# A change to a kernel

A Trainium2 kernel in raw Bass. Each change is traced through the code before it is run; then its result is given, and at the end why.

## The inputs

From the reference program:

~~~python
D_MODEL = 1024
BATCH = 1
SEQ = 1024
DEPTH = 1
GRID_W = 64
HEAD_DIM = 64
RW_HEADS = 4
RW_WIDTH = RW_HEADS * HEAD_DIM
RW_DECAY_RANK = 32
RW_ICLR_RANK = 32
RW_GATE_RANK = 64
RW_GN_EPS = 64e-5
NA_HEADS = 4
NA_WIDTH = NA_HEADS * HEAD_DIM
NA_WIN_ROWS = 8
NA_WIN_COLS = 16
MLA_HEADS = 8
MLA_Q_RANK = 256
MLA_KV_RANK = 128
MLA_NOPE_DIM = 64
MLA_ROPE_DIM = 32
MLA_V_DIM = 64
MLA_WIDTH = MLA_HEADS * MLA_V_DIM
ROPE_THETA = 10000.0
Q_BLOCK = 128
MIX_WIDTH = RW_WIDTH + NA_WIDTH + MLA_WIDTH
RW_IN = 3 * RW_WIDTH + 2 * RW_DECAY_RANK + 2 * RW_ICLR_RANK + RW_GATE_RANK
NA_IN = 3 * NA_WIDTH
MLA_IN = MLA_Q_RANK + MLA_KV_RANK + MLA_ROPE_DIM
IN_WIDTH = RW_IN + NA_IN + MLA_IN
D_FF = -(-8 * D_MODEL // (3 * 256)) * 256
DN_ALPHA = (2 * DEPTH) ** 0.25
DN_BETA = (8 * DEPTH) ** -0.25
LN_EPS = 1e-5
RMS_EPS = 1e-6
NEG_INF = -1e30
kernel_name = "hybrid_rwkv7_natten2d_mla_encoder"
~~~

The reference program's inputs, by name, type and shape:

~~~text
x: float32 [1, 1024, 1024]
ln_in_g: float32 [1024]
ln_in_b: float32 [1024]
w_in: float32 [1, 1024, 2144]
rw_mu: float32 [1, 2, 960]
rw_w0: float32 [1, 2, 256]
rw_w2: float32 [1, 2, 32, 256]
rw_a0: float32 [1, 2, 256]
rw_a2: float32 [1, 2, 32, 256]
rw_g2: float32 [1, 64, 256]
rw_k_k: float32 [1, 256]
rw_k_a: float32 [1, 256]
rw_r_k: float32 [1, 4, 64]
rw_gn_g: float32 [1, 256]
rw_gn_b: float32 [1, 256]
na_rpb: float32 [1, 4, 15, 31]
mla_q_norm_g: float32 [1, 256]
mla_w_q_b: float32 [1, 256, 768]
mla_kv_norm_g: float32 [1, 128]
mla_w_kv_b: float32 [1, 128, 1024]
w_out: float32 [1, 1024, 1024]
ln1_g: float32 [1, 1024]
ln1_b: float32 [1, 1024]
w_ffn_gate: float32 [1, 1024, 2816]
w_ffn_up: float32 [1, 1024, 2816]
w_ffn_down: float32 [1, 2816, 1024]
ln2_g: float32 [1, 1024]
ln2_b: float32 [1, 1024]
~~~

## The kernel

This version passes the check below. Parts that the changes do not touch are left out, as marked.

~~~python
from contextlib import ExitStack
import concourse.bass as bass
from concourse import mybir
F32 = mybir.dt.float32
F32R = mybir.dt.float32r
ALU = mybir.AluOpType
ACT = mybir.ActivationFunctionType
AX = mybir.AxisListType
ds = bass.ds
P = 128
T = 1024
D = 1024
NT = T // P
KT = D // P
HALF = 512
NH = T // HALF
D_FF = 2816
FT = D_FF // P
# ... lines 19 to 31 left out
PARAMS = {}
def _params():
    at = 0
    for name, n in (("ln_in_g", 8), ("ln_in_b", 8), ("mu0", 8), ("mu1", 8), ("w0", 4), ("a0", 4),
                    ("k_k", 2), ("k_a", 2), ("r_k", 2), ("gn_g", 2), ("gn_b", 2), ("qn_g", 2),
                    ("kvn_g", 1), ("ln1_g", 8), ("ln1_b", 8)):
        PARAMS[name] = (at, n)
        at += n
    return at
NPAR = _params()
# ... lines 42 to 50 stand in the diff
          9: ("S0-",), 10: ("V0",), 11: ("KR1",), 12: ("S1-",), 13: ("V1",), 14: ("tok1",), 15: ("KR0",), 16: ("R0",),
          17: ("AX1",), 18: ("AX0",)}
TOGETHER = ("G6", "D6")
def plan():
    jobs = [("A", 0, 0, 0), ("A", 1, 0, 0)]
    for i in range(NT + 1):
        for n, (kind, m) in enumerate(HOPS):
# ... lines 58 to 66 left out
LEVEL_JOBS = {kind for kind, _ in HOPS}
ACT_JOBS = [j for j in PLAN if j[0] in ("A", "G", "GT", "D", "G5", "D5", "G6", "tok", "V", "AX", "U")]
DVE_JOBS = [j for j in PLAN if j[0] in ("A", "E", "D5", "D6", "KR", "R", "S", "Y")]
DONE_AT = {j: n + 1 for n, j in enumerate(PLAN)}
ACT_AT = {j: n + 1 for n, j in enumerate(ACT_JOBS)}
# ... lines 72 to 79 left out
def bank_plan():
    banks, ring, turn = {}, 0, [0, 0]
# ... lines 82 to 85 left out
        elif kind in TOGETHER:
            banks[job] = (4 + turn[0], 6 + turn[1])
            turn = [1 - turn[0], 1 - turn[1]]
        elif kind in LEVEL_JOBS:
            banks[job] = (4 + 2 * d + turn[d],)
            turn[d] = 1 - turn[d]
        elif kind in ("A", "KR", "R"):
# ... lines 93 to 98 left out
    last, before = {}, {}
    for job in PLAN:
        before[job] = sorted({last[b] for b in banks[job] if b in last})
# ... lines 102 to 104 left out
class Chain:
    def __init__(self, eng, sem):
        self.eng, self.sem, self.base, self.n = eng, sem, 0, 0
    def add(self, ins):
        ins.then_inc(self.sem, 1)
        self.n += 1
    def wait(self):
        self.eng.wait_ge(self.sem, self.base + self.n)
# ... lines 113 to 118 left out
def hybrid_encoder(nc, a, out):
    with ExitStack() as ctx:
        def sb(name, cols, dt=F32):
            return ctx.enter_context(nc.sbuf_tensor(name, [P, cols], dt))
        def sem(name):
            return ctx.enter_context(nc.semaphore(name))
# ... lines 125 to 135 left out
        def reg(at, cols):
            return arena[:, at:at + cols]
        def rounded(name, at, cols):
            return nc.alloc_sbuf_tensor_at(name, [P, cols], F32R, offset=arena_at + 4 * at)[:, :]
        def cst(c, n=1):
            return consts[:, c * P:(c + n) * P]
        def pcol(name, i=0, rows=slice(0, P)):
            at, n = PARAMS[name]
# ... lines 144 to 173 left out
        def window(row):
            first = min(max(row - 4, 0), 8)
# ... lines 176 to 219 left out
        at = [ST0, ST0 + 10240]
# ... lines 221 to 266 left out
        w_out = [reg(at, 1024) for at in (18 * 1024, 19 * 1024, guard_at + 1792, 46 * 1024, 16 * 1024, 17 * 1024,
# ... lines 268 to 270 left out
        h1_hi = [rounded(f"h1_hi{k}", *tiles(24 + k, 1)) for k in range(KT)]
        h1_lo = [rounded(f"h1_lo{k}", *tiles(32 + k, 1)) for k in range(KT)]
        h1_tmp = [[reg(at + HALF * j, HALF) for j in range(4)] for at in (1024 * 42, MIX0)]
        def mixed_bank(t):
            return 0 if t == 2 else 4 + 2 * (t % 2)
        w_hi = [[rounded(f"w_hi{b}{n}", *tiles(40 + 4 * b + 2 * n, 1)) for n in range(2)] for b in range(2)]
        w_lo = [[rounded(f"w_lo{b}{n}", *tiles(41 + 4 * b + 2 * n, 1)) for n in range(2)] for b in range(2)]
        EARLY = 14
        def act_tile(f):
            return reg(1024 * (f + 8 if f < EARLY else f - EARLY), 1024)
        def act_at(f, hf):
# ... lines 282 to 306 stand in the diff
        def bank(b, cols=HALF, rows=slice(0, P)):
            return psum[rows, b, 0:cols]
        def two_banks(b):
            return psum[:, b:b + 2, :].rearrange("p e (q t) -> p e q t", t=P)
        bn = stats[:, 0:NT * 12].rearrange("p (t s) -> p t s", t=NT)
        mv = stats[:, 96:96 + 2 * NT].rearrange("p (t s) -> p t s", t=NT)
        sd = stats[:, 112:120]
        rs = stats[:, 120:128]
        shift2 = stats[:, 304:308]
# ... lines 316 to 354 left out
        def taken(eng, job):
            if job in ACT_AT:
                eng.wait_ge(out_a, ACT_AT[job])
            if job in DVE_AT:
                eng.wait_ge(out_v, DVE_AT[job])
        def computed(eng, job):
            eng.wait_ge(job_done, DONE_AT[job])
        gn_mean, gn_centred, gn_sq, gn_var, gn_ms, gn_sd, o_rw = (
            sem("gn_mean"), sem("gn_centred"), sem("gn_sq"), sem("gn_var"), sem("gn_ms"), sem("gn_sd"), sem("o_rw"))
        w_out_in, resid_in, rows1_in = [sem(f"w_out_in{k}") for k in range(4)], sem("resid_in"), sem("rows1_in")
        mixed, sum1, spilled1 = sem("mixed"), sem("sum1"), sem("spilled1")
        raw_in = [sem("gate_in"), sem("up_in")]
        w_hi_ready = [sem("gate_hi_ready"), sem("up_hi_ready")]
# ... lines 368 to 393 stand in the diff
        def _(sp):
            for t in range(NT):
                sp.dma_start(resid[:, t, :], a["x"][t]).then_inc(x_in[t // 2], 16)
# ... lines 397 to 438 left out
            for n, w in enumerate(("w_gate", "w_up")):
# ... lines 440 to 442 left out
            def gate_up_load(j, c):
                for n, w in enumerate(("w_gate", "w_up")):
# ... lines 445 to 449 left out
            sp.dma_start(resid_dram, reg(X0, 8192)).then_inc(spilled1, 16)
            with sp.Fori(0, (FT - 4) // 2) as j:
                for b in range(2):
# ... lines 453 to 478 stand in the diff
                load_both(f)
            both_used(HF - 2)
            for f in range(2):
                load_one(2, f)
            both_used(HF - 1)
# ... lines 484 to 496 stand in the diff
        def _(pool):
            own = Chain(pool, pool_own)
            pool.dma_start(par[:, :], a["params"]).then_inc(par_in, 16)
# ... lines 500 to 568 left out
            def own_blocks(full, compact, which, i):
                for d in range(2):
                    pool.wait_ge(xt_ready, XTC_AT[d, 4, i])
                    rows64 = halves_of(d)[which]
                    for at in (rows64.start, rows64.start + 32):
                        rows = slice(at, at + 32)
# ... lines 575 to 586 left out
                own_blocks(X, Xcs[i % 2], 0, i)
            pool.wait_ge(rows1_in, 32)
            for t in range(NT):
                pool.wait_ge(ln_tr, 2 * KT + 8 * (t // 4 + 1))
# ... lines 591 to 610 stand in the diff
                pool.tensor_tensor(resid2[:, t], resid2[:, t], ln2_rows[1], ALU.add).then_inc(y_pool, 1)
        @block.scalar
        def _(act):
            for hf in range(2):
                act.wait_ge(var_ready, hf + 1)
                act.activation(sd[:, 4 * hf:4 * hf + 4], mv[:, 4 * hf:4 * hf + 4, 1], ACT.Sqrt).then_inc(sd_ready, 1)
            act.wait_ge(par_in, 16)
            def p_hi(j):
                act.wait_ge(w_in_ready[j % 2], 16 * (j // 2) + 16)
                act.activation(w_parts[j % 2][0], w_raw[j % 2], ACT.Copy).then_inc(p_hi_ready, 1)
            def wv_hi(n):
                act.activation(wv_part(n, 0), wv_raw[:, 2 * n:2 * n + 2, :], ACT.Copy).then_inc(wv_hi_ready, 1)
            for hf in range(2):
                def copy_even(k):
# ... lines 625 to 627 left out
                    act.activation(h_tmp[k % 4], bank(k), ACT.Identity,
                                   bias=pcol("ln_in_b", k), scale=pcol("ln_in_g", k)).then_inc(h_tmp_ready[0], 1)
                copy_even(0)
                for k in range(KT):
                    act.wait_ge(h_tmp_ready[k % 2], 4 * hf + k // 2 + 1)
                    act.activation(h_hi[k][:, hf * HALF:(hf + 1) * HALF], h_tmp[k % 4], ACT.Copy).then_inc(h_hi_ready, 1)
# ... lines 634 to 637 left out
            for j in range(NM):
                act.wait_ge(proj_done, j + 1 + NSLOT)
                act.activation(proj[:, j, 1:1 + HALF], bank(2 * (j % 2)), ACT.Copy).then_inc(evac_a, 1)
# ... lines 641 to 649 left out
            for t in range(NT):
                act.wait_ge(vproj_done, t + 1)
                act.activation(v_na[:, t, :], bank(t, 256), ACT.Copy).then_inc(v_half, 1)
# ... lines 653 to 672 left out
            for n in range(NU + 5):
# ... lines 674 to 682 left out
                if 2 <= n <= NU + 1:
# ... lines 684 to 687 left out
                    act.activation(na_et[:, u % 2], bank(2 + u % 2), ACT.Copy).then_inc(na_et_ready, 1)
# ... lines 689 to 699 left out
                if n >= 5:
# ... lines 701 to 703 left out
                    for e in range(2):
                        act.activation(mix[64 * e:64 * e + 64, 2 + hp, 64 * row:64 * row + 64],
                                       psum[0:64, 6 + b, 64 * e:64 * e + 64], ACT.Copy).then_inc(na_mixed, 1)
            def copy_queries(i, b):
                act.wait_ge(pr_q, 2 * i + (b + 1))
                act.activation(halves(q_hi[b][0:64, :]), psum[0:64, 0:2, :], ACT.Copy).then_inc(q_nope, 1)
            def copy_keys(i, b):
                act.wait_ge(pr_k, 2 * i + (b + 1))
                act.activation(halves(k_hi[b][0:64, :]), psum[0:64, 2:4, :], ACT.Copy).then_inc(k_nope, 1)
                act.wait_ge(pr_v, 2 * i + (b + 1))
                act.activation(vh[b][:, :, 0:64], psum[:, 4:6, :].rearrange("p h (t c) -> p (h t) c", c=P)[:, :, 64:128],
                               ACT.Copy).then_inc(v_ready, 1)
                act.wait_ge(q_rope, 2 * i + (b + 1))
                act.activation(q_hi[b][64:96, :], q_raw[b][64:96, :], ACT.Copy).then_inc(q_rounded, 1)
            def copy_max(i, b):
                act.wait_ge(mt_done, 2 * i + (b + 1))
                act.activation(max_row[0:NT, b, :], psum[0:NT, 4, 0:P], ACT.Copy).then_inc(mt_copied, 1)
                act.wait_ge(max_in[b], 16 * i + 16)
                act.activation(q_hi[b][96:97, :], q_raw[b][96:97, :], ACT.Copy).then_inc(max_ready, 1)
# ... lines 723 to 738 left out
            def head_exps(i, b, ahead, ahead2, with_decays=False, last=False):
# ... lines 740 to 754 left out
                act.activation(halves((last_sums if last else inv_sum)[64 * b:64 * b + 64, :]), psum[64:128, 6:8, :],
                               ACT.Copy).then_inc(sums_copied, 1)
# ... lines 757 to 771 left out
            for hp in range(2):
                act.wait_ge(gate_done, hp + 1)
                act.activation(halves(gate_o[:, hp]), psum[:, 4 + 2 * hp:6 + 2 * hp, :], ACT.Copy).then_inc(gate_ready, 1)
# ... lines 775 to 809 left out
            def weights_hi(n, b, j, c):
                act.wait_ge(raw_in[n], 32 * j + 16 * (c + 1))
                act.activation(w_hi[b][n], raw_w[n], ACT.Copy).then_inc(w_hi_ready[n], 1)
            for hf in range(2):
                act.wait_ge(var_ready, NH + hf + 1)
                act.activation(sd[:, 4 * hf:4 * hf + 4], mv[:, 4 * hf:4 * hf + 4, 1], ACT.Sqrt).then_inc(sd_ready, 1)
# ... lines 816 to 826 left out
                for k in range(KT):
                    act.wait_ge(h_tmp_ready[k % 2], KT + 4 * hf + k // 2 + 1)
                    act.activation(h1_hi[k][:, hf * HALF:(hf + 1) * HALF], h1_tmp[hf][k % 4], ACT.Copy).then_inc(h_hi_ready, 1)
# ... lines 830 to 837 left out
            def silu(dst, b, j, c):
                act.wait_ge(ff_done, 2 * j + (c + 1))
                act.activation(halves(dst), psum[:, 4 * b:4 * b + 2, :], ACT.Silu).then_inc(silu_ready, 1)
            for first, at0, times in ((0, 8192, EARLY // 2), (EARLY, 0, (FT - EARLY) // 2 - 1)):
                if first:
                    act.wait_ge(spilled1, 16)
                with act.Fori(0, times) as j:
                    for b in range(2):
# ... lines 846 to 879 stand in the diff
        @block.vector
        def _(v):
            own = Chain(v, dve)
            for hf in range(2):
                for t in range(4 * hf, 4 * hf + 4):
                    v.wait_ge(x_in[t // 2], 32)
                    for j in range(2):
                        own.add(v.bn_stats(bn[:, t, 6 * j:6 * j + 6], resid[:, t, j * HALF:(j + 1) * HALF]))
                    own.wait()
                    own.add(v.bn_aggr(mv[:, t, :], bn[:, t, :]))
                own.wait()
                v.tensor_scalar(mv[:, 4 * hf:4 * hf + 4, 1], mv[:, 4 * hf:4 * hf + 4, 1], LN_EPS, None,
                                ALU.add).then_inc(var_ready, 1)
            for hf in range(2):
                v.wait_ge(sd_ready, hf + 1)
                own.add(v.reciprocal(rs[:, 4 * hf:4 * hf + 4], sd[:, 4 * hf:4 * hf + 4]))
                own.wait()
                for t in range(4 * hf, 4 * hf + 4):
                    v.tensor_scalar(resid[:, t, :], resid[:, t, :], mv[:, t, 0:1], rs[:, t:t + 1],
                                    ALU.subtract, ALU.mult).then_inc(norm_ready, 1)
            v.wait_ge(par_in, 16)
            def p_lo(j):
                v.wait_ge(p_hi_ready, j + 1)
                v.tensor_tensor(w_parts[j % 2][1], w_raw[j % 2], w_parts[j % 2][0], ALU.subtract).then_inc(p_lo_ready, 1)
            for hf in range(2):
                for k in range(0, KT, 2):
# ... lines 906 to 908 left out
                    for j in range(k, k + 2):
                        v.wait_ge(h_hi_ready, 8 * hf + j + 1)
                        v.tensor_tensor(h_lo[j][:, hf * HALF:(hf + 1) * HALF], h_tmp[j % 4],
                                        h_hi[j][:, hf * HALF:(hf + 1) * HALF], ALU.subtract).then_inc(h_lo_ready, 1)
# ... lines 913 to 923 left out
            for j in range(NM):
                v.wait_ge(proj_done, j + 1 + NSLOT)
                v.tensor_copy(proj[:, j, 1 + HALF:1 + T], bank(2 * (j % 2) + 1)).then_inc(evac_v, 1)
# ... lines 927 to 942 left out
                if j == NM - 2:
                    for n in range(4):
                        v.wait_ge(wv_hi_ready, n + 1)
                        v.tensor_tensor(wv_part(n, 1), wv_raw[:, 2 * n:2 * n + 2, :], wv_part(n, 0),
                                        ALU.subtract).then_inc(wv_lo_ready, 1)
# ... lines 948 to 1015 left out
            for b in (1, 0):
                v.tensor_tensor(k_lo[b][64:96, :], k_raw[64:96, :], k_hi[b][64:96, :], ALU.subtract).then_inc(kpe_ready, 1)
            def head_parts(i, b, before=False):
# ... lines 1019 to 1026 left out
                v.tensor_tensor(halves(q_lo[b][0:64, :]), psum[0:64, 0:2, :], halves(q_hi[b][0:64, :]),
                                ALU.subtract).then_inc(q_split, 1)
                v.wait_ge(k_nope, 2 * i + (b + 1))
                v.tensor_tensor(halves(k_lo[b][0:64, :]), psum[0:64, 2:4, :], halves(k_hi[b][0:64, :]),
                                ALU.subtract).then_inc(k_split, 1)
# ... lines 1032 to 1034 left out
                v.tensor_tensor(q_lo[b][64:96, :], q_raw[b][64:96, :], q_hi[b][64:96, :], ALU.subtract).then_inc(q_split, 1)
# ... lines 1036 to 1133 left out
            for job in PLAN:
# ... lines 1135 to 1199 left out
                elif kind == "Y":
                    ychunk = y_out[:, :, at_chunk(d, i)]
                    v.tensor_tensor(ychunk, bank(b0, 256).rearrange("p (h t) -> p h t", h=2), ychunk, ALU.add).then_inc(out_v, 1)
# ... lines 1203 to 1227 left out
            def normalise1(hf):
# ... lines 1229 to 1231 left out
                for t in range(4 * hf, 4 * hf + 4):
                    v.tensor_scalar(resid[:, t, :], resid[:, t, :], mv[:, t, 0:1], rs[:, t:t + 1],
                                    ALU.subtract, ALU.mult).then_inc(norm_ready, 1)
            def transposed1(hf):
                for k in range(0, KT, 2):
# ... lines 1237 to 1239 left out
                    for j in range(k, k + 2):
                        v.wait_ge(h_hi_ready, 2 * KT + 8 * hf + j + 1)
                        v.tensor_tensor(h1_lo[j][:, hf * HALF:(hf + 1) * HALF], h1_tmp[hf][j % 4],
                                        h1_hi[j][:, hf * HALF:(hf + 1) * HALF], ALU.subtract).then_inc(h_lo_ready, 1)
            def weights_lo(n, b, j, c):
                v.wait_ge(w_hi_ready[n], 2 * j + (c + 1))
                v.tensor_tensor(w_lo[b][n], raw_w[n], w_hi[b][n], ALU.subtract).then_inc(w_lo_ready[n], 1)
            v.wait_ge(resid_in, 16)
            for t in range(NT):
# ... lines 1249 to 1257 left out
                if t % 4 == 3:
                    hf = t // 4
                    v.tensor_scalar(mv[:, 4 * hf:4 * hf + 4, 1], mv[:, 4 * hf:4 * hf + 4, 1], LN_EPS, None,
# ... lines 1261 to 1267 left out
            def times_up(dst, b, j, c):
                v.wait_ge(silu_ready, 2 * j + (c + 1))
                v.tensor_tensor(halves(dst), psum[:, 4 * b + 2:4 * b + 4, :], halves(dst), ALU.mult).then_inc(ff_ready, 1)
            for first, at0, times in ((0, 8192, EARLY // 2), (EARLY, 0, (FT - EARLY) // 2 - 1)):
                with v.Fori(0, times) as j:
                    for b in range(2):
# ... lines 1274 to 1298 stand in the diff
                to = resid2[:, rows, HALF * cols:HALF * cols + HALF]
                done, read = ((x_done, x_read), (y_done, y_read))[w]
                v.wait_ge(done, 4 * phase + t + 1)
                if (phase, w) in ((0, 1), (2, 0), (2, 1)):
                    before = {(0, 1): x_read, (2, 0): y_read, (2, 1): x_read}[phase, w]
                    v.wait_ge(before, 4 * (phase // 2) + t + 1)
                    ins = v.tensor_tensor(to, bank(4 * w + t), to, ALU.add)
                else:
                    ins = v.scalar_tensor_tensor(out=to, in0=to, scalar=ALPHA, in1=bank(4 * w + t), op0=ALU.mult, op1=ALU.add)
                ins.then_inc(read, 1)
            def add_products(phase):
                for w in range(2):
                    for t in range(4):
                        add_product(phase, w, t)
            def half_stats(t, j):
                own.add(v.bn_stats(bn[:, t, 6 * j:6 * j + 6], resid2[:, t, j * HALF:(j + 1) * HALF]))
            def variance2(t):
                own.wait()
                own.add(v.bn_aggr(mv[:, t, :], bn[:, t, :]))
                own.wait()
                v.tensor_scalar(mv[:, t, 1:2], mv[:, t, 1:2], LN_EPS, None, ALU.add).then_inc(var_ready, 1)
            def reciprocal2(t):
# ... lines 1321 to 1373 stand in the diff
            for hf in range(2):
                pe.wait_ge(norm_ready, 4 * hf + 4)
                for k in range(KT):
                    if hf:
# ... lines 1378 to 1383 left out
            def project(b, i, j, ahead=False):
# ... lines 1385 to 1388 left out
                for hf in range(NH):
                    cols = slice(hf * HALF, (hf + 1) * HALF)
                    if ahead:
                        pe.wait_ge(h_lo_ready, 8 * hf + 8)
                    for k in range(KT):
                        for n, (w, x) in enumerate(((w_hi_b, h_hi), (w_hi_b, h_lo), (w_lo_b, h_hi))):
# ... lines 1395 to 1443 left out
            for n in range(NU + 5):
                if n < NU:
                    row, hp, b = n // 2, n % 2, n % 2
                    first = window(row)[0]
# ... lines 1448 to 1460 left out
                if 3 <= n <= NU + 2:
                    u = n - 3
                    row, hp, b = u // 2, u % 2, u % 2
                    first = window(row)[0]
# ... lines 1465 to 1583 left out
            for job in PLAN:
# ... lines 1585 to 1600 left out
                elif kind == "KR":
                    for hp in range(2):
                        for e in range(2):
                            rows = slice(64 * e, 64 * e + 64)
                            both = prod[rows, ::3, 2 * d + hp, at_chunk(d, i)]
# ... lines 1606 to 1757 left out
            def gate_up(b, j, c, hfs=range(NH)):
                for n in range(2):
                    pe.wait_ge(w_lo_ready[n], 2 * j + (c + 1))
                    for hf in hfs:
                        cols = slice(hf * HALF, (hf + 1) * HALF)
                        for k in range(KT):
                            for i, (w, x) in enumerate(((w_hi, h1_hi), (w_hi, h1_lo), (w_lo, h1_hi))):
                                mm = pe.matmul(bank(4 * b + 2 * n + hf), w[b][n][:, P * k:P * k + P], x[k][:, cols],
                                               start=(k == 0 and i == 0), stop=(k == KT - 1 and i == 2))
                if 1 in hfs:
                    mm.then_inc(ff_done, 1)
# ... lines 1769 to 1773 left out
            gate_up(1, 0, 1)
            with pe.Fori(0, FT // 2 - 1) as j:
                for b in range(2):
                    pe.wait_ge(ff_ready, 2 * j + (b + 1))
# ... lines 1778 to 1786 stand in the diff
                phase, f, w = p
                split_done(pe, p)
                last = f == HF - 1
                for t in range(4):
                    if f == 0:
                        if phase == 0:
                            pe.wait_ge(ff_ready, FT - 1 + w)
                        else:
                            pe.wait_ge((x_read, y_read)[w], 4 * (phase - 1) + t + 1)
                    mm = down(p, t, f == 0 and phase <= w, last)
                    if last:
                        mm.then_inc((x_done, y_done)[w], 1)
                if not last:
                    mm.then_inc(product_done, 1)
            for t in range(4):
                pe.wait_ge(x_read, 9 + t)
                for f in range(HF):
                    split_done(pe, (3, f, 0))
                    mm = down((3, f, 0), t, False, f == HF - 1)
# ... lines 1806 to 1823 left out
    own = 32 * (row // 32) + np.arange(32)[None, :]
# ... lines 1825 to 1835 left out
def rope():
# ... lines 1837 to 1840 left out
    one = np.concatenate([np.concatenate([cos, cos]), np.concatenate([-sin, sin])], 0)
    return np.ascontiguousarray(np.concatenate([one, one], 0), np.float32)
def layout(x, ln_in_g, ln_in_b, w_in, rw_mu, rw_w0, rw_w2, rw_a0, rw_a2, rw_g2, rw_k_k, rw_k_a,
# ... lines 1844 to 1857 left out
    def put(name, v):
        at, n = PARAMS[name]
# ... lines 1860 to 1871 left out
    z["rows"] = np.stack([np.asarray(v).reshape(-1) for v in (ln_in_g, ln_in_b, ln1_g, ln1_b, ln2_g, ln2_b)])
    z["consts"] = tables()
    z["rope"] = rope()
    lora = np.zeros((10, P, P), f)
    for d in range(2):
        for hp in range(2):
            lora[2 * d + hp, 32 * d:32 * d + 32] = np.asarray(rw_w2)[0, d][:, hp * P:(hp + 1) * P]
            lora[4 + 2 * d + hp, 64 + 32 * d:96 + 32 * d] = np.asarray(rw_a2)[0, d][:, hp * P:(hp + 1) * P]
    for hp in range(2):
        lora[8 + hp, 0:64] = np.asarray(rw_g2)[0][:, hp * P:(hp + 1) * P]
    z["lora"] = lora.transpose(1, 0, 2)
    dc = np.clip(np.arange(64)[None, :] - np.arange(64)[:, None] + 15, 0, NDC - 1)
    z["rpb"] = np.asarray(na_rpb)[0][:, :, dc].reshape(2, 2, NDR, 64, 64).transpose(1, 3, 0, 2, 4).reshape(P, 2, NDR, 64)
    wq = np.asarray(mla_w_q_b)[0].reshape(2, P, 8, 96)
    sw = list(range(96)) + list(range(80, 96)) + list(range(64, 80))
    z["w_q"] = wq[:, :, :, sw].transpose(2, 1, 0, 3)
    z["w_kv"] = np.asarray(mla_w_kv_b)[0].reshape(P, 8, P).transpose(1, 0, 2)
# ... lines 1889 to 1895 stand in the diff
    from concourse.bass_utils import run_bass_kernel_spmd
    nc = bacc.Bacc("TRN2", target_bir_lowering=False, num_devices=1)
    arrays = layout(**inputs)
    aps = {n: nc.dram_tensor(f"in_{n}", v.shape, mybir.dt.from_np(v.dtype), kind="ExternalInput").ap()
# ... lines 1900 to 1903 left out
    return r.results[0]["out_y"].reshape(1, T, D)
~~~

## The check

Each version is built for the chip and then run in the instruction-level simulator with its race detector on. The run must end, and the outputs must be finite and agree with the reference within bounds. A version can fail by a data race, a semaphore race, a deadlock, NaN or inf, wrong values, a read of memory that it has not written, or a refusal by the build. The simulator fills memory that was never written with NaN and refuses most reads of bytes that still belong to an earlier tile. The race detector takes semaphore waits and drains, with what follows from them, as order. Queue order serves between TensorE's matmuls and transposes, except in the row-tile case below; on another engine it does not order a compute instruction's write after an earlier compute instruction's read, whatever the distance. It also counts as data races, when nothing orders them, two engines on one PSUM bank and 32-partition quadrant, reads included; two matmuls from different row tiles of one tiling mode into one bank and quadrant; and two Pool instructions in which different Q7 cores both read or both write the same 16 partitions, the cores being counted from each operand's start partition. A wait on an engine's compute instruction covers its earlier compute instructions. Most reads of SBUF or PSUM bytes last written under another tensor's name are refused, padding included.

## Change 1, to the kernel above

~~~diff
--- before.py
+++ after.py
@@ -42,9 +42,12 @@
 HF = FT // 2
 RING = [(phase, f, w) for phase in range(3) for f in range(HF) for w in range(2)]
 SPLITS = [p for r in RING for p in ([r, (3, r[1], 0)] if r[0] == 2 and r[2] else [r])]
-SPLIT_AT = {p: n + 1 for n, p in enumerate(SPLITS)}
+STEPS = list(dict.fromkeys(p[:2] for p in SPLITS))
+LEFT_AT = {p: n + 1 for n, p in enumerate(SPLITS)}
+RIGHT_AT = {p: n + 1 for n, p in enumerate(STEPS)}
 RING_AT = {p: n for n, p in enumerate(RING)}
 NSLOTS = 4
+POOL_ROWS = 2
 NDR, NDC = 15, 31
 HOPS = [(kind, m) for m in range(1, 5) for kind in ("G", "GT", "D", "E")] + [(kind, 0) for kind in ("G5", "D5", "G6", "D6")]
 BESIDE = {0: ("R1-",), 1: ("tok0-",), 2: ("U1-",), 3: ("A1+",), 4: ("U0-",), 5: ("Y1-",), 7: ("A0+",), 8: ("Y0-",),
@@ -282,25 +285,38 @@
             return 1024 * (f + 8 if f < EARLY else f - EARLY) + HALF * hf
         def act_half(f, hf):
             return reg(act_at(f, hf), HALF)
-        wd_one = [reg(1024 * n, 1024).rearrange("p (f c) -> p f c", f=2) for n in (22, 23)]
+        wd_one = [reg(1024 * n, 1024) for n in (22, 23)]
         wd_both = [reg(1024 * n, 2048).rearrange("p (d f c) -> p d f c", d=2, f=2) for n in (38, 22)]
         t4_at = 1024 * 32
-        ring_parts = [[rounded(f"ring{n}_{part}", 1024 * (40 + 2 * n) + HALF * j, HALF) for j, part in
-                       enumerate(("a_hi", "a_lo", "b_hi", "b_lo"))] for n in range(NSLOTS)]
-        last_parts = [[rounded(f"last{f}_{part}", at, HALF) for part, at in
-                       (("a_hi", act_at(f, 1)), ("a_lo", act_at(f + HF, 1)), ("b_hi", act_at(f, 0)),
-                        ("b_lo", t4_at + HALF * f))] for f in range(HF)]
         def neg_t4(f):
             return reg(t4_at + HALF * f, HALF)
-        def parts(p):
-            return last_parts[p[1]] if p[0] == 3 else ring_parts[RING_AT[p] % NSLOTS]
-        def operands(p):
+        def sum2_left(f):
+            return neg_t4(f)
+        left_ring = [[rounded(f"left{n}_{part}", 1024 * (40 + n) + HALF * j, HALF) for j, part in enumerate(("hi", "lo"))]
+                     for n in range(NSLOTS)]
+        right_ring = [[rounded(f"right{n}_{part}", 1024 * (44 + 2 * n + j), 1024) for j, part in enumerate(("hi", "lo"))]
+                      for n in range(2)]
+        left_last = [[rounded(f"left_last{f}_{part}", at, HALF) for part, at in
+                      (("hi", act_at(f, 1)), ("lo", act_at(f + HF, 1)))] for f in range(HF)]
+        right_last = [[rounded(f"right_last{f}_{part}", at, HALF) for part, at in
+                       (("hi", act_at(f, 0)), ("lo", t4_at + HALF * f))] for f in range(HF)]
+        def left_parts(p):
+            return left_last[p[1]] if p[0] == 3 else left_ring[RING_AT[p] % NSLOTS]
+        def right_parts(step):
+            return right_last[step[1]] if step[0] == 3 else right_ring[(HF * step[0] + step[1]) % 2]
+        def right_part(p, part):
             phase, f, w = p
-            one, both = wd_one[f % 2], wd_both[f % 2]
-            return {(0, 0): (act_half(f, 0), one[:, 0]), (0, 1): (act_half(f + HF, 0), one[:, 1]),
-                    (1, 0): (both[:, 1, 0], both[:, 1, 1]), (1, 1): (act_half(f, 1), both[:, 0, 0]),
-                    (2, 0): (act_half(f, 0), one[:, 0]), (2, 1): (act_half(f + HF, 0), one[:, 1]),
-                    (3, 0): (act_half(f + HF, 1), neg_t4(f))}[phase, w]
+            if phase == 3:
+                return right_last[f][part]
+            n = 1 - w if phase == 1 else w
+            return right_ring[(HF * phase + f) % 2][part][:, HALF * n:HALF * n + HALF]
+        def left_raw(p):
+            phase, f, w = p
+            return {(0, 0): act_half(f, 0), (0, 1): act_half(f + HF, 0), (1, 0): sum2_left(f), (1, 1): act_half(f, 1),
+                    (2, 0): act_half(f, 0), (2, 1): act_half(f + HF, 0), (3, 0): act_half(f + HF, 1)}[phase, w]
+        def right_raw(step):
+            phase, f = step
+            return {0: wd_one[f % 2], 1: wd_both[f % 2][:, 1].rearrange("p f c -> p (f c)"), 2: wd_one[f % 2], 3: neg_t4(f)}[phase]
         resid2 = reg(1024 * 24, 8192).rearrange("p (t c) -> p t c", t=NT)
         ln2_rows = [reg(1024 * j, 1024) for j in (38, 39)]
         psum = ctx.enter_context(nc.psum_tensor("psum", [P, 8, HALF], F32))
@@ -368,26 +384,29 @@
         w_lo_ready = [sem("gate_lo_ready"), sem("up_lo_ready")]
         wd_one_in, wd_both_in = [sem(f"wd_one_in{b}") for b in range(2)], [sem(f"wd_both_in{b}") for b in range(2)]
         ff_done, silu_ready, ff_ready = sem("ff_done"), sem("silu_ready"), sem("ff_ready")
-        a_hi_ready, b_hi_ready, a_lo_ready, b_lo_ready = (sem("a_hi_ready"), sem("b_hi_ready"), sem("a_lo_ready"),
-                                                          sem("b_lo_ready"))
-        s3_s1_ready, s2_s4_ready, t_ready = sem("s3_s1_ready"), sem("s2_s4_ready"), sem("t_ready")
-        def s_summed(eng, n, f):
-            eng.wait_ge({1: s3_s1_ready, 2: s2_s4_ready, 3: s3_s1_ready, 4: s2_s4_ready}[n], 2 * f + {1: 2, 2: 1, 3: 1, 4: 2}[n])
-        def t_summed(eng, n, f):
-            eng.wait_ge(t_ready, 3 * HF + f + 1 if n == 3 else 3 * f + {1: 1, 2: 2, 4: 3}[n])
+        left_hi_ready, right_hi_ready, left_lo_ready, right_lo_ready = (
+            sem("left_hi_ready"), sem("right_hi_ready"), sem("left_lo_ready"), sem("right_lo_ready"))
+        left_sums, right_sums = sem("left_sums"), sem("right_sums")
         product_done, x_done, y_done, x_read, y_read = (sem("product_done"), sem("x_done"), sem("y_done"), sem("x_read"),
                                                         sem("y_read"))
         resid2_in, rows2_in, rs2, norm2, y_pool, y_dve = (
             sem("resid2_in"), sem("rows2_in"), sem("rs2"), sem("norm2"), sem("y_pool"), sem("y_dve"))
         def split_done(eng, p):
-            eng.wait_ge(a_lo_ready, SPLIT_AT[p])
-            eng.wait_ge(b_lo_ready, SPLIT_AT[p])
+            eng.wait_ge(left_lo_ready, LEFT_AT[p])
+            eng.wait_ge(right_lo_ready, RIGHT_AT[p[:2]])
         def multiplied(eng, p):
             phase, f, w = p
             if f == HF - 1:
                 eng.wait_ge((x_done, y_done)[w], 4 * phase + 4)
             else:
                 eng.wait_ge(product_done, RING_AT[p] - 2 * phase + 1)
+        def left_summed(eng, f):
+            eng.wait_ge(left_sums, 4 * f + 4)
+        def right_summed(eng, step):
+            phase, f = step
+            eng.wait_ge(right_sums, {1: 3 * f + 2, 2: 3 * HF + f + 1, 3: 3 * f + 3}[phase])
+        def one_count(phase, f):
+            return 16 * ((phase // 2) * ((HF + 1 - f % 2) // 2) + f // 2 + 1)
         out_sem = sem("out_written")
         block = ctx.enter_context(nc.Block())
         @block.sync
@@ -453,26 +472,25 @@
                     gate_up_load(j, 3 + b)
             gate_up_load(0, FT - 1)
             def load_one(phase, f):
-                d = 0 if phase == 0 else 2
-                sp.dma_start(wd_one[f % 2], a["w_down"][f, :, d:d + 2, :]).then_inc(wd_one_in[f % 2], 16)
+                d = 0 if phase == 0 else 1024
+                sp.dma_start(wd_one[f % 2], a["w_down"][f, :, d:d + 1024]).then_inc(wd_one_in[f % 2], 16)
             def load_both(f):
-                sp.dma_start(wd_both[f % 2].rearrange("p d f c -> p (d f) c"), a["w_down"][f]).then_inc(wd_both_in[f % 2], 16)
+                sp.dma_start(wd_both[f % 2].rearrange("p d f c -> p (d f c)"), a["w_down"][f]).then_inc(wd_both_in[f % 2], 16)
             def both_used(f):
-                split_done(sp, (1, f, 1))
-                s_summed(sp, 4, f)
-                t_summed(sp, 4, f)
+                sp.wait_ge(right_lo_ready, RIGHT_AT[1, f])
+                right_summed(sp, (3, f))
             for f in range(2):
                 sp.wait_ge(w_lo_ready[f], FT)
                 load_one(0, f)
             sp.wait_ge(ff_done, FT)
             load_both(0)
             for f in range(2, HF):
-                split_done(sp, (0, f - 2, 1))
+                sp.wait_ge(right_lo_ready, RIGHT_AT[0, f - 2])
                 load_one(0, f)
                 if f < 2 + NT:
                     t = f - 2
                     sp.dma_start(resid2[:, t, :], resid_dram[:, 1024 * t:1024 * t + 1024]).then_inc(resid2_in, 16)
-            split_done(sp, (0, HF - 1, 1))
+            sp.wait_ge(right_lo_ready, RIGHT_AT[0, HF - 1])
             load_both(1)
             for f in range(2, HF):
                 both_used(f - 2)
@@ -484,13 +502,13 @@
             for b in range(2):
                 sp.dma_start(ln2_rows[b], a["rows"][4 + b:5 + b, :].partition_broadcast(P)).then_inc(rows2_in, 16)
             for f in range(2, HF):
-                split_done(sp, (2, f - 2, 1))
+                sp.wait_ge(right_lo_ready, RIGHT_AT[2, f - 2])
                 load_one(2, f)
-            for t in range(NT):
-                if t < 4:
+            for t in (*range(POOL_ROWS, 4), *range(POOL_ROWS), *range(4, NT)):
+                if t < POOL_ROWS:
                     sp.wait_ge(y_pool, t + 1)
                 else:
-                    sp.wait_ge(y_dve, t - 3)
+                    sp.wait_ge(y_dve, t - POOL_ROWS + 1)
                 sp.dma_start(out[t], resid2[:, t, :]).then_inc(out_sem, 16)
             sp.wait_ge(out_sem, 16 * NT)
         @block.gpsimd
@@ -591,20 +609,8 @@
                 own.add(pool.tensor_tensor(resid[:, t, :], resid[:, t, :], ln1_rows[0], ALU.mult))
                 own.wait()
                 pool.tensor_tensor(resid[:, t, :], resid[:, t, :], ln1_rows[1], ALU.add).then_inc(resid_ready, 1)
-            for f in range(HF):
-                both = wd_both[f % 2]
-                pool.wait_ge(wd_both_in[f % 2], 16 * (f // 2) + 16)
-                pool.tensor_tensor(both[:, 0, 0], both[:, 1, 0], both[:, 0, 0], ALU.subtract).then_inc(t_ready, 1)
-                t_summed(pool, 1, f)
-                pool.tensor_tensor(both[:, 1, 1], both[:, 1, 1], both[:, 0, 0], ALU.subtract).then_inc(t_ready, 1)
-                t_summed(pool, 2, f)
-                pool.tensor_tensor(neg_t4(f), both[:, 0, 1], both[:, 1, 1], ALU.subtract).then_inc(t_ready, 1)
-            for f in range(HF):
-                one = wd_one[f % 2]
-                pool.wait_ge(wd_one_in[f % 2], 16 * ((HF + 1 - f % 2) // 2 + f // 2) + 16)
-                pool.tensor_tensor(one[:, 0], one[:, 1], one[:, 0], ALU.subtract).then_inc(t_ready, 1)
             pool.wait_ge(rows2_in, 32)
-            for t in range(4):
+            for t in range(POOL_ROWS):
                 pool.wait_ge(norm2, t + 1)
                 own.add(pool.tensor_tensor(resid2[:, t], resid2[:, t], ln2_rows[0], ALU.mult))
                 own.wait()
@@ -846,34 +852,42 @@
                         silu(arena[:, ds(j * 2048 + (at0 + 1024 * b), 1024)], b, j, first + b)
                         for n in range(2):
                             weights_hi(n, b, j, first + b + 2)
-            def split_hi(p):
+            def left_hi(p):
                 phase, f, w = p
-                src_a, src_b = operands(p)
-                a_hi, a_lo, b_hi, b_lo = parts(p)
                 if phase == 3:
-                    split_done(act, (2, f, 0))
+                    act.wait_ge(left_lo_ready, LEFT_AT[1, f, 1])
                 elif RING_AT[p] >= NSLOTS:
                     multiplied(act, RING[RING_AT[p] - NSLOTS])
-                if phase in (0, 3):
-                    act.wait_ge(ff_ready, f + HF * (w or phase // 3) + 1)
+                if phase == 0:
+                    act.wait_ge(ff_ready, f + HF * w + 1)
                 else:
-                    s_summed(act, {(1, 0): 2, (1, 1): 1, (2, 0): 3, (2, 1): 4}[phase, w], f)
-                act.activation(a_hi, src_a, ACT.Copy).then_inc(a_hi_ready, 1)
-                if phase == 0 or (phase, w) == (2, 1):
-                    act.wait_ge(wd_one_in[f % 2], 16 * ((phase // 2) * ((HF + 1 - f % 2) // 2) + f // 2) + 16)
+                    left_summed(act, f)
+                act.activation(left_parts(p)[0], left_raw(p), ACT.Copy).then_inc(left_hi_ready, 1)
+            def right_hi(step):
+                phase, f = step
+                if phase == 3:
+                    act.wait_ge(left_lo_ready, LEFT_AT[2, f, 0])
+                elif RING_AT[phase, f, 1] >= NSLOTS:
+                    multiplied(act, RING[RING_AT[phase, f, 1] - NSLOTS])
+                if phase == 0:
+                    act.wait_ge(wd_one_in[f % 2], one_count(0, f))
                 else:
-                    t_summed(act, {(1, 0): 2, (1, 1): 1, (2, 0): 3, (3, 0): 4}[phase, w], f)
-                act.activation(b_hi, src_b, ACT.Copy).then_inc(b_hi_ready, 1)
+                    right_summed(act, step)
+                act.activation(right_parts(step)[0], right_raw(step), ACT.Copy).then_inc(right_hi_ready, 1)
+            def step_hi(step):
+                phase, f = step
+                left_hi((phase, f, 0))
+                if phase < 3:
+                    left_hi((phase, f, 1))
+                right_hi(step)
             silu(act_tile(FT - 2), 0, 0, FT - 2)
-            for p in SPLITS[:2]:
-                split_hi(p)
             silu(act_tile(FT - 1), 1, 0, FT - 1)
-            for p in SPLITS[2:]:
-                split_hi(p)
+            for step in STEPS:
+                step_hi(step)
             for t in range(NT):
                 act.wait_ge(var_ready, 2 * NH + t + 1)
                 act.activation(sd[:, t:t + 1], mv[:, t, 1:2], ACT.Sqrt).then_inc(sd_ready, 1)
-                if t < 4:
+                if t < POOL_ROWS:
                     act.wait_ge(rs2, t + 1)
                     act.activation(resid2[:, t], resid2[:, t], ACT.Identity, bias=shift2[:, t:t + 1],
                                    scale=rs[:, t:t + 1]).then_inc(norm2, 1)
@@ -1274,25 +1288,48 @@
                         times_up(arena[:, ds(j * 2048 + (at0 + 1024 * b), 1024)], b, j, first + b)
                         for n in range(2):
                             weights_lo(n, b, j, first + b + 2)
-            def split_lo(p):
-                src_a, src_b = operands(p)
-                a_hi, a_lo, b_hi, b_lo = parts(p)
-                v.wait_ge(a_hi_ready, SPLIT_AT[p])
-                v.tensor_tensor(a_lo, src_a, a_hi, ALU.subtract).then_inc(a_lo_ready, 1)
-                v.wait_ge(b_hi_ready, SPLIT_AT[p])
-                v.tensor_tensor(b_lo, src_b, b_hi, ALU.subtract).then_inc(b_lo_ready, 1)
-            def first_sums(f):
-                v.wait_ge(a_lo_ready, SPLIT_AT[0, f, 0])
-                v.tensor_tensor(act_half(f, 0), act_half(f, 0), act_half(f, 1), ALU.subtract).then_inc(s3_s1_ready, 1)
-                s_summed(v, 3, f)
+            def left_lo(p):
+                hi, lo = left_parts(p)
+                v.wait_ge(left_hi_ready, LEFT_AT[p])
+                v.tensor_tensor(lo, left_raw(p), hi, ALU.subtract).then_inc(left_lo_ready, 1)
+            def right_lo(step):
+                hi, lo = right_parts(step)
+                v.wait_ge(right_hi_ready, RIGHT_AT[step])
+                v.tensor_tensor(lo, right_raw(step), hi, ALU.subtract).then_inc(right_lo_ready, 1)
+            def step_lo(step):
+                phase, f = step
+                left_lo((phase, f, 0))
+                if phase < 3:
+                    left_lo((phase, f, 1))
+                right_lo(step)
+            def sums_of_left(f):
+                a11, a12, a21, a22 = act_half(f, 0), act_half(f + HF, 0), act_half(f, 1), act_half(f + HF, 1)
                 v.wait_ge(ff_ready, f + HF + 1)
-                v.tensor_tensor(act_half(f, 1), act_half(f, 1), act_half(f + HF, 1), ALU.add).then_inc(s3_s1_ready, 1)
-            def second_sums(f):
-                s2 = operands((1, f, 0))[0]
-                t_summed(v, 1, f)
-                v.tensor_tensor(s2, act_half(f + HF, 1), act_half(f, 0), ALU.subtract).then_inc(s2_s4_ready, 1)
-                s_summed(v, 2, f)
-                v.tensor_tensor(act_half(f + HF, 0), act_half(f + HF, 0), s2, ALU.subtract).then_inc(s2_s4_ready, 1)
+                v.wait_ge(left_lo_ready, LEFT_AT[0, f, 1])
+                v.tensor_tensor(a11, a11, a21, ALU.subtract).then_inc(left_sums, 1)
+                v.wait_ge(left_sums, 4 * f + 1)
+                v.tensor_tensor(a21, a21, a22, ALU.add).then_inc(left_sums, 1)
+                v.wait_ge(ff_done, FT)
+                v.tensor_tensor(sum2_left(f), a22, a11, ALU.subtract).then_inc(left_sums, 1)
+                v.wait_ge(left_sums, 4 * f + 3)
+                v.tensor_tensor(a12, a12, sum2_left(f), ALU.subtract).then_inc(left_sums, 1)
+            def sums_of_right(f):
+                both = wd_both[f % 2]
+                b11, b12, b22 = both[:, 0, 0], both[:, 1, 0], both[:, 1, 1]
+                v.wait_ge(wd_both_in[f % 2], 16 * (f // 2) + 16)
+                v.tensor_tensor(b12, b12, b11, ALU.subtract).then_inc(right_sums, 1)
+                v.wait_ge(right_sums, 3 * f + 1)
+                v.tensor_tensor(b22, b22, b12, ALU.subtract).then_inc(right_sums, 1)
+            def last_of_right(f):
+                b21, t2 = wd_both[f % 2][:, 0, 1], wd_both[f % 2][:, 1, 1]
+                v.wait_ge(left_lo_ready, LEFT_AT[1, f, 0])
+                left_summed(v, f)
+                v.wait_ge(right_sums, 3 * f + 2)
+                v.tensor_tensor(neg_t4(f), b21, t2, ALU.subtract).then_inc(right_sums, 1)
+            def difference_of_right(f):
+                b12, b22 = wd_one[f % 2][:, 0:HALF], wd_one[f % 2][:, HALF:1024]
+                v.wait_ge(wd_one_in[f % 2], one_count(2, f))
+                v.tensor_tensor(b12, b22, b12, ALU.subtract).then_inc(right_sums, 1)
             def add_product(phase, w, t):
                 rows, cols = {(0, 0): (t, 0), (0, 1): (t, 0), (1, 0): (t, 1), (1, 1): (4 + t, 1), (2, 0): (4 + t, 1),
                               (2, 1): (t, 1), (3, 0): (4 + t, 0)}[phase, w]
@@ -1321,53 +1358,58 @@
                 v.wait_ge(sd_ready, 2 * NH + t + 1)
                 own.add(v.reciprocal(rs[:, t:t + 1], sd[:, t:t + 1]))
                 own.wait()
+            def centre2(t):
+                own.add(v.scalar_tensor_tensor(out=resid2[:, t], in0=resid2[:, t], scalar=mv[:, t, 0:1],
+                                               in1=ln2_rows[0], op0=ALU.subtract, op1=ALU.mult))
+            def scale2(t):
+                reciprocal2(t)
+                v.scalar_tensor_tensor(out=resid2[:, t], in0=resid2[:, t], scalar=rs[:, t:t + 1],
+                                       in1=ln2_rows[1], op0=ALU.mult, op1=ALU.add).then_inc(y_dve, 1)
             times_up(act_tile(FT - 2), 0, 0, FT - 2)
-            for w in range(2):
-                split_lo((0, 0, w))
-            first_sums(0)
             times_up(act_tile(FT - 1), 1, 0, FT - 1)
-            for f in range(1, HF):
-                for w in range(2):
-                    split_lo((0, f, w))
-                first_sums(f)
+            for f in range(HF):
+                step_lo((0, f))
+                sums_of_left(f)
             v.wait_ge(resid2_in, 16 * NT)
+            sums_of_right(0)
             for f in range(HF):
-                second_sums(f)
-                for w in range(2):
-                    split_lo((1, f, w))
+                step_lo((1, f))
                 if f == 0:
                     add_products(0)
-                if 3 <= f < 7:
-                    v.wait_ge(y_read, f - 2)
-                    half_stats(f - 3, 0)
+                last_of_right(f)
+                if f + 1 < HF:
+                    sums_of_right(f + 1)
+            difference_of_right(0)
             for f in range(HF):
-                for w in range(2):
-                    split_lo((2, f, w))
+                step_lo((2, f))
                 if f == 0:
                     add_products(1)
-                split_lo((3, f, 0))
+                if f + 1 < HF:
+                    difference_of_right(f + 1)
+                step_lo((3, f))
             add_products(2)
             for t in range(4):
                 v.wait_ge(y_read, 9 + t)
-                half_stats(t, 1)
+                for j in range(2):
+                    half_stats(t, j)
                 variance2(t)
+            v.wait_ge(rows2_in, 32)
             for t in range(4):
-                reciprocal2(t)
-                v.tensor_scalar(shift2[:, t:t + 1], mv[:, t, 0:1], rs[:, t:t + 1], -1.0, ALU.mult, ALU.mult).then_inc(rs2, 1)
+                if t < POOL_ROWS:
+                    reciprocal2(t)
+                    v.tensor_scalar(shift2[:, t:t + 1], mv[:, t, 0:1], rs[:, t:t + 1], -1.0, ALU.mult, ALU.mult).then_inc(rs2, 1)
+                else:
+                    centre2(t)
+                    scale2(t)
             for t in range(4, NT):
                 v.wait_ge(x_read, 5 + t)
                 half_stats(t, 1)
-            v.wait_ge(rows2_in, 32)
-            for t in range(4, NT):
                 add_product(3, 0, t - 4)
                 v.wait_ge(x_read, 9 + t)
                 half_stats(t, 0)
                 variance2(t)
-                own.add(v.scalar_tensor_tensor(out=resid2[:, t], in0=resid2[:, t], scalar=mv[:, t, 0:1],
-                                               in1=ln2_rows[0], op0=ALU.subtract, op1=ALU.mult))
-                reciprocal2(t)
-                v.scalar_tensor_tensor(out=resid2[:, t], in0=resid2[:, t], scalar=rs[:, t:t + 1],
-                                       in1=ln2_rows[1], op0=ALU.mult, op1=ALU.add).then_inc(y_dve, 1)
+                centre2(t)
+                scale2(t)
         @block.tensor
         def _(pe):
             pe.wait_ge(ident_in, 16)
@@ -1778,9 +1820,9 @@
                     gate_up(b, j, b + 2)
             def down(p, t, first, last):
                 phase, f, w = p
-                a_hi, a_lo, b_hi, b_lo = parts(p)
-                for n, (x, y) in enumerate(((a_hi, b_hi), (a_hi, b_lo), (a_lo, b_hi))):
-                    mm = pe.matmul(bank(4 * w + t), x[:, t * P:(t + 1) * P], y, start=(first and n == 0),
+                hi, lo = left_parts(p)
+                for n, (x, part) in enumerate(((hi, 0), (hi, 1), (lo, 0))):
+                    mm = pe.matmul(bank(4 * w + t), x[:, t * P:(t + 1) * P], right_part(p, part), start=(first and n == 0),
                                    stop=(last and n == 2), skip_group_check=True)
                 return mm
             for p in RING:
@@ -1889,7 +1931,7 @@
     z["w_out"] = np.asarray(w_out)[0].reshape(8, P, 1024)
     z["w_gate"] = np.asarray(w_ffn_gate)[0].reshape(KT, P, FT, P).transpose(2, 1, 0, 3)
     z["w_up"] = np.asarray(w_ffn_up)[0].reshape(KT, P, FT, P).transpose(2, 1, 0, 3)
-    z["w_down"] = np.asarray(w_ffn_down)[0].reshape(2, HF, P, 2, HALF).transpose(1, 2, 3, 0, 4).reshape(HF, P, 4, HALF)
+    z["w_down"] = np.asarray(w_ffn_down)[0].reshape(2, HF, P, 2, HALF).transpose(1, 2, 3, 0, 4).reshape(HF, P, 4 * HALF)
     return {k: np.ascontiguousarray(v) for k, v in z.items()}
 def kernel(**inputs):
     import concourse.bacc as bacc
~~~

### Trace

1. The diff, in order.
 - Tables: `SPLIT_AT` becomes `LEFT_AT` (per product) and `RIGHT_AT` (per `(phase, f)` in `STEPS`); `POOL_ROWS = 2`.
 - Buffers: `wd_one` flat; `left_ring` in tiles 40..43, `right_ring` in 44..47, `left_last`, `right_last`; `sum2_left(f)` shares bytes with `neg_t4(f)`.
 - Semaphores: `left_*`, `right_*`, `left_sums`, `right_sums`, and helper waits.
 - SP: reload waits on `right_lo_ready`; output order 2, 3, 0, 1, 4..7.
 - Pool: all right-hand sums removed; two final rows instead of four.
 - ACT: `left_hi`, `right_hi`, `step_hi`, after both last `silu` calls.
 - DVE: splits, all sums, statistics and final rows 2..7.
 - PE: `down` takes `right_part`. Layout: `w_down` is flat.

2. Is the table order the issue order? `SPLITS` in phase 2 runs (2,f,0), (2,f,1), (3,f,0), so `STEPS` ends (2,0), (3,0), (2,1), (3,1)... ACT walks `STEPS`; DVE runs `step_lo((2, f))` then `step_lo((3, f))`, both lefts before the right. Counts: LEFT_AT[0,0,1]=2, LEFT_AT[1,0,0]=23, LEFT_AT[2,0,0]=45, LEFT_AT[3,0,0]=47; RIGHT_AT[1,0]=12, RIGHT_AT[2,0]=23, RIGHT_AT[3,0]=24. The DVE increments hit these numbers.

3. Does the first ring fill overwrite live gate/up weights? Tiles 40..47 held `w_hi` and `w_lo` for both buffers. ACT first runs `silu(act_tile(FT - 1), 1, 0, FT - 1)`, which waits `ff_done` >= 22, the last gate_up. PE had waited `w_lo_ready`, so the DVE reads of `w_hi` precede it too. DVE writes each lo only after the hi count. Every ring tile is free.

4. Ring reuse. Step s has right slot s % 2; `right_hi` waits `multiplied(act, RING[RING_AT[phase, f, 1] - NSLOTS])`. For (0,2): RING_AT 5, minus 4 is (0,1)... index 1 is (0,0,1), step s-2, `product_done` >= 2. For (1,1): index 25-4=21 is (0,10,1), so `y_done` >= 4. For (2,10): index 65-4=61 is (2,8,1), `product_done` >= 58. PE completes matmuls in program order, as the Trainium skill's TensorE page states, so w=0 of that step is done as well. Left slots keep the four-product distance. Lo writes follow their hi writes through the semaphore, so they inherit the same order.

5. Are the operands the right ones? The host layout is (column half, row half, 512), so columns 0, 512, 1024, 1536 are b11, b21, b12, b22. Phase 0 loads `0:1024`: A11 with b11, A12 with b21. In `sums_of_right`, T1=b12-b11 lands in b12 and T2=b22-T1 in b22. `right_part` uses `n = 1 - w` in phase 1: w=0 takes T2, w=1 takes T1, matching S2 and S1. Then neg_t4=b21-T2. Phase 2 has T3=b22-b12 at n=0 and b22 at n=1, against S3 and S4. The left sums repeat a11-a21, a21+a22, a22-S3, a12-S2. The algebra is unchanged.

6. Races in `sums_of_left`. f=0: `left_lo_ready` >= 2 puts both lo reads, and through them the ACT reads, before the writes of a11 and a12. The second sum waits `left_sums` >= 1 before writing a21; the fourth waits >= 3. f=10 uses 41, 43 and total 44. `sum2_left(f)` spans tiles 32 to 37.5, formerly `h1_lo`; `v.wait_ge(ff_done, FT)` closes the PE reads. It stays clear of `wd_both[0]` in tile 38.

7. Does `neg_t4(f)` overwrite S2 too soon? S2 is read by ACT, by `left_lo((1, f, 0))` and by the fourth left sum. `last_of_right` waits `LEFT_AT[1, f, 0]`, `left_summed(v, f)` and `right_sums` >= 3f+2. All three readers are covered, on DVE's own earlier reads too.

8. `right_sums` numbering: 1, 2 from `sums_of_right(0)`, 3 from `last_of_right(0)`, 4, 5, then 6; the last of phase 1 is 33, and differences give 34..44. `right_summed` asks 3f+2, 33+f+1 and 3f+3, which agree. Only DVE increments it.

9. In-place phase 3. `left_hi` writes over a21 after LEFT_AT[1,f,1], the last S1 reader. `left_lo` writes over a22; the sums that read a22 precede through `left_summed` on ACT and then `left_hi_ready`. `right_hi` writes over S3 after LEFT_AT[2,f,0]. `right_lo` overwrites neg_t4 after the hi read it. Each reader is accounted for.

10. Reload counts. `one_count(2, 1)` = 16*(5+0+1) = 96, with five odd phase-0 loads; `one_count(2, 0)` = 16*7 = 112, with six even ones. `wd_both[1]` (tiles 22, 23) loads after RIGHT_AT[0,10]. Phase-2 `wd_one` loads follow `both_used(9)`: RIGHT_AT[1,9] and `right_sums` >= 30, which includes the b21 read. Later ones wait RIGHT_AT[2,f-2]. `ln2_rows` in tiles 38 and 39 follow `both_used(10)`.

11. Is there a cycle? `sums_of_right(2)` needs the reload after `both_used(0)`, satisfied by `last_of_right(0)` and right_lo (1,0), both earlier on DVE. `difference_of_right(2)` needs RIGHT_AT[2,0], also earlier. `resid2_in` >= 128 comes from SP after RIGHT_AT[0,7] at the latest, also earlier. `add_products(0)` needs phase 0 on PE, whose splits are all issued; ACT's step (1,2) waits on phase-1 products, which need those adds, and DVE does the adds straight after step (1,0). No cycle remains in the printed lines.

12. The tail. `half_stats` for rows 0..3 now runs after `y_read` 9+t, past all adds of both column halves. `variance2` waits the stats, so `centre2` may overwrite the row. `centre2` reads mv after `own.wait()`; `scale2` waits the reciprocal and, through the same chain, the centring. ACT's t=0 waits `rs2` 1, and DVE gets there on ACT's first new Sqrt; t=1 likewise, then ACT goes on to t=2. `x_read` 13..16 gate the last column half of rows 4..7. `y_dve` counts 1..6 for rows 2..7, matching `t - POOL_ROWS + 1`; `y_pool` 1, 2 for rows 0, 1.

13. Legality. Moved sums are SBUF `tensor_tensor` over 128 partitions, allowed on VectorE. The moving operand remains a 512-column slice, one bank. Ring regions replace the same eight tiles. Removing Pool's sums drops no wait its last rows need: they wait `rows2_in` and `norm2`.

14. Weighing: no fault was found. The riskiest new access is the shared storage of S2 and `neg_t4(f)`, closed by `v.wait_ge(left_lo_ready, LEFT_AT[1, f, 0])` and `left_summed(v, f)`. The forecast is a pass; the remaining doubt lies in unprinted lines.

Verdict before the run: it passes the check (chance of passing: 88 in 100).

### Result

The version passed the check.

## Why change 1 passed

A near version failed with a data race:

~~~text
RaceCondition: Single-core race (core 0)
WRITE(right0_hi_113) without proper synchronization with prior op READ(right0_hi_113) which is PE instruction #6278, but this WRITE is only synchronized with PE instructions through #6266.
Prior Instruction I-11679 :  PE Matmult out=[dt.float32@psum_set+1536:[[4096, 128], [1, 512]]] in=[dt.float32r@right0_hi_113_set:[[1024, 128], [1, 512]], dt.float32r@left0_lo_106_set+384:[[512, 128], [1, 128]]] start_tensor_calc=False stop_tensor_calc=True tile_size=(128, 128) tile_position=(0, 0)  update:S[x_done]++1
[cut]
~~~

From that version to this one:

~~~diff
--- before.py
+++ after.py
@@ -304,5 +304,5 @@
             return left_last[p[1]] if p[0] == 3 else left_ring[RING_AT[p] % NSLOTS]
         def right_parts(step):
-            return right_last[step[1]] if step[0] == 3 else right_ring[step[1] % 2]
+            return right_last[step[1]] if step[0] == 3 else right_ring[(HF * step[0] + step[1]) % 2]
         def right_part(p, part):
             phase, f, w = p
@@ -310,5 +310,5 @@
                 return right_last[f][part]
             n = 1 - w if phase == 1 else w
-            return right_ring[f % 2][part][:, HALF * n:HALF * n + HALF]
+            return right_ring[(HF * phase + f) % 2][part][:, HALF * n:HALF * n + HALF]
         def left_raw(p):
             phase, f, w = p
@@ -1315,5 +1315,6 @@
                 v.tensor_tensor(a12, a12, sum2_left(f), ALU.subtract).then_inc(left_sums, 1)
             def sums_of_right(f):
-                (b11, b21), (b12, b22) = ((wd_both[f % 2][:, i, j] for j in range(2)) for i in range(2))
+                both = wd_both[f % 2]
+                b11, b12, b22 = both[:, 0, 0], both[:, 1, 0], both[:, 1, 1]
                 v.wait_ge(wd_both_in[f % 2], 16 * (f // 2) + 16)
                 v.tensor_tensor(b12, b12, b11, ALU.subtract).then_inc(right_sums, 1)
~~~

The right ring has two slots and `HF` is 11. The weakest place is the phase boundary: (0,10) and (1,0) are consecutive steps, both with even `f`. `(HF * step[0] + step[1]) % 2` numbers steps across phases, so they get slots 0 and 1. Before writing (1,0), `right_hi` waits for `RING[23 - NSLOTS]`, that is index 19, (0,9,1): `product_done` >= 20. Step (0,9) is the last reader of slot 1, so the wait fits.

The near version chose the slot by `step[1] % 2`. Both steps then fell on slot 0, while the wait still covered only (0,9). The message's read fits (0,10,0): it reads `right0_hi` and `left0_lo` (index 20, slot 0), writes bank 3 (the offset 1536 counts fp32 elements, as the partition step of 4096 does: 3 * 512) and increments `x_done`. The write is likely the `ACT.Copy` of `right_hi((1, 0))`; the message does not name its engine. It is synchronized through #6266, 12 short of #6278, which fits the 4 * 3 matmuls of (0,10,0).

The deciding rule comes from the code and the message: the wait must cover the previous user of the slot. In the pass, slot distance and wait distance are both two steps.

On a chip. No chip run of this version is shown, and a pass in the simulator leaves that open.

The trace in hindsight. Step 4 decided it: right slot s % 2 over global steps, against a wait for step s-2. Its hand trips were (0,2), (1,1) and (2,10); (1,0), where the near version broke, follows from its general rule but was not run by hand. Recounted: index 5-4=1, 25-4=21, 65-4=61, with `product_done` >= 58 for the last. Step 3 rests on `tiles`, and steps 3 and 6 on the `h1` and weight regions, whose helper is left out. The pass settles for this checker the doubts over S2 and `neg_t4(f)` storage, the in-place phase 3, the reload counts and deadlock.

To carry over. When a ring is regrouped over nested loops, check at every outer boundary that the slot index and the reuse wait count the same distance; an odd inner trip count breaks a two-slot index that restarts with each phase when the reuse wait counts two steps across phases.
